# A change to a kernel

A Trainium2 kernel in raw Bass. Each change is traced through the code before it is run; then its result is given, and at the end why.

## The inputs

From the reference program:

~~~python
D_MODEL = 1024
BATCH = 1
SEQ = 256
DEPTH = 2
HGRN_HEADS = 8
HGRN_EXPAND = 128
HGRN_VDIM = 128
HGRN_KEY_WIDTH = HGRN_HEADS * HGRN_EXPAND
HGRN_VAL_WIDTH = HGRN_HEADS * HGRN_VDIM
HGRN_SCALE = HGRN_EXPAND ** -0.5
CHUNK = 64
F_MIN = 1e-6
CONV_CH = D_MODEL
CONV_K = 3
D_FF = 2816
N_EXPERTS = 8
TOP_K = 2
EPS = 1e-6
N_DENSE = (DEPTH + 1) // 2
N_MOE = DEPTH // 2
IN_SPLITS = (HGRN_KEY_WIDTH, HGRN_KEY_WIDTH, HGRN_VAL_WIDTH, HGRN_VAL_WIDTH,
             CONV_CH, CONV_CH, CONV_CH, D_MODEL, D_MODEL)
IN_WIDTH = sum(IN_SPLITS)
DEPTH_2 = 4
N_MIXERS = 3
N_HYENA = (DEPTH_2 + 2) // 3
N_ATTN = (DEPTH_2 + 1) // 3
N_POOL = DEPTH_2 // 3
HY_ORDER = 2
HY_SHORT = 3
HY_EMB = 33
HY_BANDS = (HY_EMB - 1) // 2
HY_FW = 64
HY_INNER = 2
HY_TARGET = 1e-2
HY_FAST_PCT = 0.3
HY_SLOW_PCT = 1.5
HY_MIN_DECAY = math.log(HY_TARGET) / HY_SLOW_PCT
HY_MAX_DECAY = math.log(HY_TARGET) / HY_FAST_PCT
HEAD_DIM = 64
N_HEADS = D_MODEL // HEAD_DIM
N_KV = N_HEADS // 4
WINDOW = 128
def setup_inputs(seed=0):
    out = dict(first_inputs(seed))
    for name, value in second_inputs(seed + 1).items():
        if name != "x":
            out[name + "_2"] = value
    return out
def setup_inputs(seed=0):
    import zlib
    import numpy as np
    out = dict(_drawn_inputs(seed))
    spreads = {}
    factors = {'lower_bounds': 3.55,
     'norm_mix_2': 2.992,
     'hy_b_in_2': 4.079,
     'hy_conv_b_2': 3.91,
     'hy_f_b1_2': 3.917,
     'hy_f_freq_2': 8.0,
     'at_q_gain_2': 8.0,
     'at_k_gain_2': 8.0,
     'at_sink_2': 8.0,
     'pl_b_2': 3.997,
     'pl_scale_2': 38.231,
     'norm_ffn_2': 4.029,
     'hy_b_out_2': 4.496,
     'rel_table_2': 3.459}
    for name, (base, spread) in spreads.items():
        noise = np.random.default_rng([zlib.crc32(name.encode()), seed]).standard_normal(out[name].shape)
        drawn = base * np.exp(spread * noise) if base else spread * noise
        out[name] = jnp.asarray(drawn.astype(out[name].dtype))
    for name, factor in factors.items():
        out[name] = (out[name] * factor).astype(out[name].dtype)
    return out
~~~

## The kernel

This version passes the check below. Parts that the changes do not touch are left out, as marked.

~~~python
import math
from contextlib import ExitStack, nullcontext
import numpy as np
import concourse.bass as bass
from concourse import mybir
F32 = mybir.dt.float32
F32R = mybir.dt.float32r
I32 = mybir.dt.int32
U8 = mybir.dt.uint8
ALU = mybir.AluOpType
ACT = mybir.ActivationFunctionType
AX = mybir.AxisListType
D = 1024
L = 256
T8 = 8
DFF = 2816
CAP = 128
# ... lines 18 to 20 left out
NSPLIT = 4
# ... lines 22 to 33 left out
    at, out = 0, {}
# ... lines 35 to 52 left out
        self.sem, self.when, self.bank_of, self.before = sem, {}, {}, {}
# ... lines 54 to 58 left out
        self.panels = dict.fromkeys(("pe", "act", "dve"), 0)
        self.fed = dict.fromkeys(("act", "dve"), 0)
    def up(self, name, *event):
        self.count[name] += 1
        if event:
            self.when[event] = (self.sem[name], self.count[name])
        return self.sem[name], 1
    def land(self, name, *event):
        self.count[name] += 16
        if event:
            self.when[event] = (self.sem[name], self.count[name])
        return self.sem[name], 16
    def note(self, name, *event):
        self.when[event] = (self.sem[name], self.count[name])
    def at(self, *event):
        assert event in self.when or self.counting, event
        return self.when.get(event) or (None, 0)
    def own(self, name):
        return self.sem[name], self.count[name]
# ... lines 78 to 82 left out
        self.before[group], self.owner[b] = self.owner[b], group
        self.bank_of[group] = b
        return b
    def release(self, *group):
        self.held.discard(self.bank_of[group])
# ... lines 88 to 91 left out
    reciprocal = memset = dma_start = wait_ge = copy_predicated = tensor_reduce = tensor_tensor_scan = op
# ... lines 93 to 101 left out
        self.X = sb("X", [128, T8, L])
        self.HX = sb("HX", [128, 2, T8, L], F32R)
# ... lines 104 to 108 left out
        self.ident = sb("ident", [128, 128])
# ... lines 110 to 113 left out
        self.epst = self.lbt[:, 34:35]
        self.small = sb("small", [128, 256])
        self.qkg = sb("qkg", [128, 2])
        self.hsb = sb("hsb", [128, L])
        self.work = sb("work", [128, WORK])
# ... lines 119 to 126 left out
        self.SELR = rounded("SELR", 8, [128, 2, 2, 128])
        self.HXB = rounded("HXB", 6, [128, 2, T8, L])
        self.rs = sb("rs", [128, L])
        self.rst = self.lbt[:, 32:34]
        self.over = sb("over", [128, 1], I32)
        self.psum = [ctx.enter_context(nc.psum_tensor(f"ps{i}", [128, 512], F32)) for i in range(8)]
        self.sq = self.buf8(11)
        self.wide_rs = self.rs[:, :].unsqueeze(1).to_broadcast([128, 2, L])
    def buf(self, i, n=1):
        return self.work[:, i * BUF:(i + n) * BUF]
    def buf8(self, i):
        return self.buf(i).rearrange("p (t n) -> p t n", t=T8)
    def col(self, name, i=0):
        c = COLS[name] + i
        return self.par[:, c:c + 1]
def kview(w, c0, c1, k0=0, k1=None):
# ... lines 143 to 158 left out
        for part in (1, 0, 2, 4, 6, 5, 7, 3, 8):
# ... lines 160 to 176 left out
    for part in (4, 0, 5, 1, 2, 3):
# ... lines 178 to 191 left out
        for off, kt, n, src in panels[i]:
# ... lines 193 to 214 left out
    hi = m.whi[:, i % NSPLIT, 0:n].bitcast(F32)
# ... lines 216 to 233 left out
def pe_take(e, k, m, *group):
    b = k.bank(*group)
    if k.before[group]:
        e.wait_ge(*k.at("free", *k.before[group]))
    return m.psum[b]
def pe_hold(e, k, m, *group):
    o = pe_take(e, k, m, *group)
    k.held.add(k.bank_of[group])
    return o
def ps(k, m, *group):
    return m.psum[k.bank_of.get(group, 0)]
# ... lines 245 to 255 left out
def pe_gemm(e, k, m, s, name, x, cols, fresh=None, after=None):
    for j in cols:
        i = pe_panel(e, k, m)
        w = weights(m, i, 8, 256)
        o = pe_take(e, k, m, "g", s, name, j)
        pe_weights_still(e, k, o[:, 0:L], w, 0, x, 0, 8, 0, fresh=fresh)
        fresh = None
        pe_weights_still(e, k, o[:, L:2 * L], w, 128, x, 0, 8, 0).then_inc(*k.up("mm", "g", s, name, j))
        k.note("mm", "used", i)
        if after:
            after(j)
# ... lines 267 to 278 left out
def act_rstd(e, k, m, s, rstd):
    e.wait_ge(*k.at("sums", s))
    o = ps(k, m, "sum", s)
    e.activation(rstd, o[:, 0:L], ACT.Ln, bias=m.epst[:, 0:1], scale=1.0 / D).then_inc(*k.up("act", "free", "sum", s))
    e.wait_ge(*k.own("act"))
    e.activation(rstd, rstd, ACT.Exp, scale=-0.5).then_inc(*k.up("act", "rstd", s))
def pe_last_sums(e, k, m, s, whole=True):
    o = pe_take(e, k, m, "sum", s)
    e.wait_ge(*k.at("sq sum", s))
    i = e.matmul(o[:, 0:L], m.ones[:, :], m.sq[:, 0, :], start=True, stop=whole)
    for c in () if whole else (6, 7):
        e.wait_ge(*k.at("sq", s, c))
        i = e.matmul(o[:, 0:L], m.ones[:, :], m.sq[:, c, :], start=False, stop=c == 7)
    i.then_inc(*k.up("mm", "sums", s))
# ... lines 293 to 304 left out
def dve_scale(e, k, m, s, c, h, rstd, gain):
    e.wait_ge(*k.at("rstd", s))
    e.wait_ge(*k.at("x", s, c))
    e.scalar_tensor_tensor(h[:, c, :], m.X[:, c, :], gain(c), rstd, ALU.mult, ALU.mult).then_inc(*k.up("dve", "h", s, c))
def low_part(e, k, m, s, c, h, engine):
    e.wait_ge(*k.at("hh", s, c))
    hi = m.HX[:, 0, c, :].bitcast(F32)
# ... lines 312 to 321 left out
def act_ahead(e, k, m, s, c0, n, nxt):
    if nxt:
        dst, gain = nxt
        for c in range(c0, c0 + n):
            e.wait_ge(*k.at("x", s, c))
            e.activation(dst[:, 0, c, :], m.X[:, c, :], ACT.Copy, scale=gain(c)).then_inc(*k.up("act", "xh", s, c))
    act_square(e, k, m, s, c0, n)
def dve_ahead(e, k, m, s, c0, n, nxt):
    if nxt:
        dst, gain = nxt
        for c in range(c0, c0 + n):
# ... lines 333 to 338 stand in the diff
    o = ps(k, m, "g", s, name, j)[:, :].rearrange("p (a n) -> p a n", a=2)
    e.tensor_tensor(dst.rearrange("p (a n) -> p a n", a=2), o, m.wide_rs, ALU.mult).then_inc(*k.up("dve", "free", "g", s, name, j))
def pool_times_norm(e, k, m, s, name, j, x, *event):
    e.wait_ge(*k.at("free", "g", s, name, j))
    v = x.rearrange("p (a n) -> p a n", a=2)
    e.tensor_tensor(v, v, m.wide_rs, ALU.mult).then_inc(*k.up("pool", *event))
def pe_factors_down(e, k, m, s, last):
    o = pe_take(e, k, m, "down", s)
    e.wait_ge(*k.at("rstd", last))
    e.wait_ge(*k.at("ident"))
    for j in range(2):
        i = e.transpose(o[:, j * 128:j * 128 + 128], m.rs[:, j * 128:j * 128 + 128], m.ident[:, :])
    i.then_inc(*k.up("mm", "down", s))
def act_factors_down(e, k, m, s):
    e.wait_ge(*k.at("down", s))
    o = ps(k, m, "down", s)[:, 0:256].rearrange("p (j n) -> p j n", j=2)
    e.activation(m.rst.unsqueeze(2), o[:, :, 0:1], ACT.Copy).then_inc(*k.up("act", "free", "down", s))
# ... lines 356 to 360 left out
    for c0 in (0, 4):
# ... lines 362 to 393 left out
    l0, l1 = lo[:, 0:8], lo[:, 8:16]
    mx, e0, e1, sm = (m.small[:, 8 * i:8 * i + 8] for i in range(4))
# ... lines 396 to 432 left out
        mm = pe_weights_still(e, k, o[:, L:2 * L], halves[h], 128, m.HX, 0, 4, 4 * h, first=h == 0, final=h == 1)
# ... lines 434 to 436 left out
def pe_hgrn(e, k, m, s, last, l):
# ... lines 438 to 474 left out
    S, G, V = m.buf(7), m.buf(0), m.buf(4)
# ... lines 476 to 487 left out
    def norm_o(j):
        if j == 0:
            for hp in range(4):
                o = pe_take(e, k, m, "on", s, hp)
                e.wait_ge(*k.at("osq", s, hp))
                e.matmul(o[:, :], m.ones[:, :], m.buf(6)[:, hp * 512:hp * 512 + 512], start=True, stop=True).then_inc(
# ... lines 494 to 500 stand in the diff
        e.wait_ge(*k.at("queries", s))
# ... lines 502 to 511 left out
def act_hgrn(e, k, m, panels, s, last, l, nxt):
# ... lines 513 to 538 left out
        e.activation(x, x, ACT.Sigmoid, scale=-1.0).then_inc(*k.up("act", "curve", s, "f", j))
# ... lines 540 to 602 left out
    for j in range(4):
        if j == 1:
# ... lines 605 to 609 left out
            for hp in range(4):
                pv = slice(hp * 512, hp * 512 + 512)
                e.wait_ge(*k.at("free", "on", s, hp))
                e.activation(m.buf(6)[:, pv], m.buf(6)[:, pv], ACT.Exp, scale=-0.5).then_inc(*k.up("act", "ors", s, hp))
        if j in (1, 2):
            for hp in (2 * j - 2, 2 * j - 1):
                e.wait_ge(*k.at("og", s, hp))
                for c in (2 * hp, 2 * hp + 1):
                    act_high(e, k, m, m.OX[:, 0, c, :], m.buf8(2)[:, c, :], "oh", s, c)
        act_panel(e, k, m, panels)
    for j in range(4):
        act_panel(e, k, m, panels)
        e.wait_ge(*k.at("merged", s, j))
        for c in (2 * j, 2 * j + 1):
# ... lines 624 to 629 stand in the diff
        e.wait_ge(*k.at("lb"))
        e.wait_ge(*k.at("curve", s, "f", j))
        for c in (2 * j, 2 * j + 1):
            om, lb = m.lbt[:, 16 + 8 * l + c:17 + 8 * l + c], m.lbt[:, 8 * l + c:8 * l + c + 1]
            e.tensor_scalar(m.buf8(0)[:, c, :], m.buf8(0)[:, c, :], om, lb, ALU.mult, ALU.add).then_inc(*k.up("dve"))
            e.tensor_scalar(m.buf8(2)[:, c, :], m.buf8(2)[:, c, :], om, None, ALU.mult).then_inc(*k.up("dve"))
# ... lines 636 to 716 left out
    for j in range(4):
        ga, gb = m.buf(10)[:, j * 512:j * 512 + 512], m.buf(1)[:, j * 512:j * 512 + 512]
        e.wait_ge(*k.at("g", s, "proj", j))
        e.tensor_tensor(ga, ga, ps(k, m, "g", s, "proj", j)[:, :], ALU.mult).then_inc(*k.up("dve", "free", "g", s, "proj", j))
        e.wait_ge(*k.own("dve"))
        e.tensor_tensor(ga, ga, gb, ALU.add).then_inc(*k.up("dve", "merged", s, j))
        for c in (2 * j, 2 * j + 1):
            e.wait_ge(*k.at("mh", s, c))
            dve_low(e, k, m, m.HX[:, 1, c, :], m.buf8(10)[:, c, :], m.HX[:, 0, c, :], "mx", s, c)
        dve_panel(e, k, m, panels)
    dve_out(e, k, m, panels, s, nxt)
def dve_out(e, k, m, panels, s, nxt):
# ... lines 729 to 734 stand in the diff
def dve_conv(e, k, m, s, l, cs):
    vp = conv_rows(m)
    for c in cs:
        o, cc = m.buf8(5)[:, c, :], m.buf8(6)[:, c, :]
        w1, w2 = (m.col("conv_w", (l * 3 + j) * 8 + c) for j in (1, 2))
        e.wait_ge(*k.at("tap", s, c))
        e.scalar_tensor_tensor(o, vp[:, c, 1:L + 1], w1, o, ALU.mult, ALU.add).then_inc(*k.up("dve"))
        e.wait_ge(*k.own("dve"))
        e.scalar_tensor_tensor(o, vp[:, c, 2:L + 2], w2, o, ALU.mult, ALU.add).then_inc(*k.up("dve"))
        e.wait_ge(*k.own("dve"))
        e.wait_ge(*k.at("normed", s, "c", 3))
        e.tensor_tensor(cc, cc, o, ALU.mult).then_inc(*k.up("dve", "conv", s, c))
# ... lines 747 to 754 left out
    n, lo, up, (pv, gv, qv, kv) = level_views(m, i)
# ... lines 756 to 789 left out
def pe_ffn(e, k, m, s, last, after=None):
# ... lines 791 to 815 left out
def act_ffn(e, k, m, panels, s, last, nxt, after=None, sums=True):
# ... lines 817 to 825 left out
        hi = m.HID[:, 0, 2 * j:2 * j + 2, :]
# ... lines 827 to 830 left out
        for part in range(3):
# ... lines 832 to 840 left out
def dve_ffn(e, k, m, panels, s, last, nxt, after=None):
# ... lines 842 to 853 left out
        hi = m.HID[:, 0, 2 * j:2 * j + 2, :]
# ... lines 855 to 858 left out
        for part in range(3):
# ... lines 860 to 882 left out
        src = ((a["hy_f_b1_2"][f], 0), (a["hy_f_bi_2"][f, 0], 1), (a["hy_f_bi_2"][f, 1], 2), (a["hy_f_freq_2"][f], 3))
# ... lines 884 to 896 left out
def dve_feature(e, k, m, st):
# ... lines 898 to 909 left out
    for c in (C1, C2, C3):
        e.wait_ge(*k.own("dve"))
        e.scalar_tensor_tensor(u, n, -c, u, ALU.mult, ALU.add).then_inc(*k.up("dve"))
# ... lines 913 to 918 left out
def moe_views(m):
    sc = m.buf(9)[:, 1280:1536]
    names = ("lg", "io", "oh1", "oh2", "cand", "tmp", "gates", "msk", "rk")
    v = {n: sc[:, 16 * i:16 * i + 16].rearrange("p (j e) -> p j e", j=2) for i, n in enumerate(names)}
    for i, n in enumerate(("m1", "m2", "i1", "ex", "w1", "w2")):
# ... lines 924 to 929 stand in the diff
    v["Y"] = m.buf(10).rearrange("p (e n) -> p e n", e=2)
    v["sil"] = m.buf(11)[:, 0:1024].rearrange("p (a n) -> p a n", a=2)
    v["hf"] = m.buf(11)[:, 1024:2048].rearrange("p (a n) -> p a n", a=2)
    v["TX"] = [m.HX[:, p].rearrange("p t n -> p (t n)").rearrange("p (j n) -> p j n", j=2) for p in range(2)]
    return v
def twice(x):
    return x.to_broadcast([128, 2, 8])
# ... lines 937 to 959 stand in the diff
    e.matmul(o[:, 8:16], m.ones[:, :], ms[:, 0:8], start=False, stop=True)
    e.matmul(o[:, 16:24], m.ones[:, :], ms[:, 0:8], start=True, stop=False)
    e.matmul(o[:, 16:24], m.ones[:, :], ms[:, 8:16], start=False, stop=True).then_inc(*k.up("mm", "rank", s))
    pe_gather(e, k, m, v, s, 0)
    for x in range(8):
# ... lines 965 to 981 left out
        for j in range(11):
            n = pe_panel(e, k, m)
            wh, wl = weights(m, n, 2, 1024)
            for kk in range(2):
# ... lines 986 to 988 left out
                for c in range(2):
                    cs = slice(c * 512, c * 512 + 512)
# ... lines 991 to 1026 left out
def pe_gather(e, k, m, v, s, p):
    for t in range(8):
        o = pe_take(e, k, m, "ga", s, p, t)
        if t == 0:
            e.wait_ge(*k.at("places", s, p))
            e.wait_ge(*k.at("tx", s))
        for part in range(2):
            for j in range(2):
                i = e.matmul(o[:, part * L:(part + 1) * L], v["TX"][part][:, j, t * 128:t * 128 + 128],
# ... lines 1036 to 1041 stand in the diff
    mm.then_inc(*k.up("mm", "sgt", s, p))
def pe_scatter(e, k, m, v, s, p):
    e.wait_ge(*k.at("y", s, 2 * p + 1))
    e.wait_ge(*k.at("free", "sgt", s, p))
    for c2 in range(4):
        o = pe_take(e, k, m, "back", s, p, c2)
        for c in range(2):
            ch = 2 * c2 + c
            for i in range(2):
# ... lines 1051 to 1068 stand in the diff
    for x in range(8):
        p, i = divmod(x, 2)
        if x == 6:
            act_hyena_loads(e, k, m, a, 0, ("ga", s, 3, 7), ("gt free", s, 2))
# ... lines 1073 to 1099 left out
def act_turn_hidden(e, k, m, s, x, j):
# ... lines 1101 to 1104 left out
    src = ps(k, m, "tr", s, x, j)[:, 0:n].rearrange("p (a n) -> p a n", n=128)
    act_high(e, k, m, m.HT[0][:, 4 * j:4 * j + n // 128, :], src, "hidh", s, x, j)
def act_gather(e, k, m, v, s, p):
    G = m.GT[p % 2]
    for t in range(8):
        e.wait_ge(*k.at("ga", s, p, t))
        if p >= 2 and t == 0:
            e.wait_ge(*k.at("gt free", s, p - 2))
        e.activation(G[:, t, :, :], ps(k, m, "ga", s, p, t)[:, :].rearrange("p (a n) -> p a n", a=2), ACT.Copy).then_inc(
            *k.up("act", "free", "ga", s, p, t))
    k.note("act", "gt", s, p)
    e.wait_ge(*k.at("sgt", s, p))
    if p >= 2:
# ... lines 1118 to 1138 stand in the diff
        e.tensor_reduce(top, v["lg"], AX.X, ALU.max).then_inc(*k.up("dve"))
        e.wait_ge(*k.own("dve"))
        e.tensor_tensor(v["cand"], v["lg"], twice(top), ALU.is_equal).then_inc(*k.up("dve"))
# ... lines 1142 to 1144 left out
        e.tensor_reduce(v["i1"], v["cand"], AX.X, ALU.min).then_inc(*k.up("dve"))
        e.wait_ge(*k.own("dve"))
        e.tensor_tensor(oh, v["io"], twice(v["i1"]), ALU.is_equal).then_inc(*k.up("dve"))
    first_max(v["m1"], v["oh1"])
# ... lines 1149 to 1151 left out
    e.tensor_tensor(v["lg"], v["lg"], v["tmp"], ALU.add).then_inc(*k.up("dve"))
# ... lines 1153 to 1159 stand in the diff
    e.reciprocal(v["w1"], v["w1"]).then_inc(*k.up("dve"))
    e.wait_ge(*k.own("dve"))
    e.tensor_tensor(v["w2"], v["w1"], v["ex"], ALU.mult).then_inc(*k.up("dve"))
    e.wait_ge(*k.own("dve"))
    e.tensor_tensor(v["oh1"], v["oh1"], twice(v["w1"]), ALU.mult).then_inc(*k.up("dve"))
# ... lines 1165 to 1181 stand in the diff
            n = hidden_width(j)
# ... lines 1183 to 1195 left out
            if j == 1 and i == 0 and p > 0:
# ... lines 1197 to 1202 stand in the diff
                dve_turn_hidden(e, k, m, s, x, 5)
    dve_scatter(e, k, m, s, 3)
def dve_turn_hidden(e, k, m, s, x, j):
    e.wait_ge(*k.at("hidh", s, x, j))
    n = hidden_width(j)
    src = ps(k, m, "tr", s, x, j)[:, 0:n].rearrange("p (a n) -> p a n", n=128)
    hi = m.HT[0][:, 4 * j:4 * j + n // 128, :]
    dve_low(e, k, m, m.HT[1][:, 4 * j:4 * j + n // 128, :], src, hi, "free", "tr", s, x, j)
# ... lines 1211 to 1223 stand in the diff
        e.wait_ge(*k.at("back", s, p, c2))
        e.tensor_tensor(x, x, ps(k, m, "back", s, p, c2)[:, :].rearrange("p (a n) -> p a n", a=2), ALU.add).then_inc(
# ... lines 1226 to 1234 stand in the diff
def crowded_weights(m, half, kt):
    return m.buf(5 + half)[:, 0:kt * 256].rearrange("p (k n) -> p k n", k=kt)
def sp_crowded(e, k, m, a):
    for x in range(8):
        panels = a["c_experts"][x]
        for j in range(11):
            for half in range(2):
# ... lines 1242 to 1244 left out
                if j < 10:
                    for k4 in range(2):
                        src = panels[4 * (j // 2) + 2 * half + k4].rearrange("p (k n) -> p k n", k=4)
# ... lines 1248 to 1252 left out
        for j in range(4):
            for n, (k0, k1) in enumerate(((0, 8), (8, 16), (16, 22))):
# ... lines 1255 to 1260 left out
                for k2 in range(k0 // 2, k1 // 2):
                    src = panels[22 + k2].rearrange("p (k n) -> p k n", k=2)
                    e.dma_start(crowded_weights(m, 0, k1 - k0)[:, 2 * k2 - k0:2 * k2 - k0 + 2, :],
                                src[:, :, 256 * j:256 * j + 256]).then_inc(*k.land("o_w1", "o y in", x, j, n))
def pe_crowded(e, k, m):
    gb, hid, so, part = crowded_views(m)
    gates = moe_views(m)["gates"]
    H = m.buf8(7)
    e.wait_ge(*k.at("o gates"))
    for p in range(4):
        for i in range(2):
            for j in range(2):
                ge = gates[:, j, 2 * p + i:2 * p + i + 1].to_broadcast([128, 128])
# ... lines 1274 to 1305 left out
    gb, hid, so, part = crowded_views(m)
# ... lines 1307 to 1315 left out
def dve_crowded(e, k, m):
    gb, hid, so, part = crowded_views(m)
    v = moe_views(m)
    e.tensor_scalar(v["msk"], v["rk"], float(CAP) - 0.5, None, ALU.is_gt).then_inc(*k.up("o_dve"))
    e.wait_ge(*k.own("o_dve"))
    e.tensor_tensor(v["gates"], v["gates"], v["msk"], ALU.mult).then_inc(*k.up("o_dve", "o gates"))
    for x in range(8):
# ... lines 1323 to 1328 left out
        for j in range(4):
            e.wait_ge(*k.at("o y", x, j, 2))
            for c in range(2):
# ... lines 1332 to 1334 left out
                X = m.X[:, 2 * j + c, :]
# ... lines 1336 to 1344 left out
FW, BW, EVEN, ODD, KR, KI = (1, 9), (2, 10), (6, 11), (5, 4), (7, 2), (8, 1)
DECAY = (4, 8)
# ... lines 1347 to 1357 left out
def scale_columns(m, o_):
    return m.lbt[:, 36 + 8 * o_:44 + 8 * o_]
def act_hyena_loads(e, k, m, a, f, *free):
# ... lines 1361 to 1363 left out
    e.dma_start(m.buf(DECAY[f]).rearrange("p (j n) -> p j n", j=2), a["c_decay"]).then_inc(*k.land("hy_in", "hy_in", f))
def act_dft_load(e, k, m, a, s):
    e.dma_start(dft_view(m), a["c_dft"]).then_inc(*k.land("misc_in", "dft", s))
def pe_filters(e, k, m, s, f, o_):
    hs, hb, fw3 = filter_rows(m, f)
    e.wait_ge(*k.at("hy_in", f))
    e.wait_ge(*k.at("sin", 2))
    for d, x in ((0, hs), (1, hb)):
        if d:
            e.wait_ge(*k.at("backward", s))
        for j in range(2):
# ... lines 1375 to 1381 stand in the diff
    e.wait_ge(*k.at("dft", s))
    for o_ in range(2):
# ... lines 1384 to 1393 stand in the diff
            mm = e.matmul(o[:, ch:ch + 1], m.buf(FW[o_])[:, ch * 128:ch * 128 + 128], m.ones[:, 0:1], start=True, stop=True)
        mm.then_inc(*k.up("mm", "l1", s, o_))
def pe_turn_z(e, k, m, s, o_, c):
    z = m.buf8(6)
# ... lines 1398 to 1400 left out
        e.wait_ge(*k.at("z", s, 0, 2 * c + 1))
# ... lines 1402 to 1408 stand in the diff
    e.wait_ge(*k.at("free", "zt", s, o_, 1, c))
    for fr in range(2):
        for part in range(2):
            o = pe_take(e, k, m, "zf", s, o_, fr, c, part)
            for j in range(2):
                mm = e.matmul(o[:, :], dft[:, part, j, fr * 128:fr * 128 + 128],
                              m.buf(0)[:, j * 1024 + c * 512:j * 1024 + c * 512 + 512], start=j == 0, stop=j == 1)
            mm.then_inc(*k.up("mm", "zf", s, o_, fr, c, part))
def pe_back(e, k, m, s, o_, c):
    dft = dft_view(m)
    Y = (m.buf(9), m.buf(10))
    e.wait_ge(*k.at("Y part", s, o_, 2 * c + 1, 1))
    for c2 in (2 * c, 2 * c + 1):
        o = pe_take(e, k, m, "zi", s, o_, c2)
        for i in range(2):
            ch = 2 * c2 + i
            for n4 in range(4):
                fr, part = divmod(n4, 2)
# ... lines 1427 to 1429 left out
def pe_hyena(e, k, m, s, last):
# ... lines 1431 to 1444 left out
    pe_gemm(e, k, m, s, "out", m.HX, range(4), fresh=("zx", s))
def act_absolute(e, k, m, s, o_):
# ... lines 1447 to 1475 stand in the diff
        if o_ == 0:
# ... lines 1477 to 1479 left out
        e.activation(m.buf(0)[:, j * 1024 + c * 512:j * 1024 + c * 512 + 512], ps(k, m, "zt", s, o_, j, c)[:, :],
                     ACT.Copy).then_inc(*k.up("act", "free", "zt", s, o_, j, c))
def act_bias_z(e, k, m, s, f, o_, c):
    z = m.buf8(6)
    e.wait_ge(*k.at("zt", s, o_, 1, c))
    for ch in range(4 * c, 4 * c + 4):
        e.activation(z[:, ch, :], z[:, ch, :], ACT.Copy, scale=m.col("hy_f_bias_2", 16 * f + 8 * o_ + ch)).then_inc(
            *k.up("act", "zb", s, o_, ch))
def act_hyena(e, k, m, a, panels, s, last, f, nxt):
# ... lines 1489 to 1500 left out
    for j in range(12):
# ... lines 1502 to 1511 left out
        for i in range(2):
            c = 2 * j + i
            e.activation(m.buf8(4 + c // 8)[:, c % 8, :], pp[c][:, 0:L], ACT.Identity, bias=m.col("hy_conv_b_2", 24 * f + c),
                         scale=m.col("hy_conv_w_2", 72 * f + c)).then_inc(*k.up("act", "tap", s, c))
# ... lines 1516 to 1529 left out
    dec = m.buf(DECAY[f]).rearrange("p (j n) -> p j n", j=2)
# ... lines 1531 to 1541 left out
    for dst, op, name in ((even, ALU.add, "even"), (odd, ALU.subtract, "odd")):
# ... lines 1543 to 1551 left out
def dve_spectrum(e, k, m, s, o_, c):
    for fr in range(2):
# ... lines 1554 to 1556 left out
        yr, yi, m0, m1 = products(m, n, sl)
# ... lines 1558 to 1573 left out
def dve_back(e, k, m, s, o_, c):
    z, gate, rn = m.buf8(6), m.buf8(4 + o_), scale_columns(m, o_)
    for c2 in (2 * c, 2 * c + 1):
        e.wait_ge(*k.at("zi", s, o_, c2))
        o = ps(k, m, "zi", s, o_, c2)
        for i in range(2):
            ch = 2 * c2 + i
            e.wait_ge(*k.at("zb", s, o_, ch))
            e.scalar_tensor_tensor(z[:, ch, :], o[:, i * L:(i + 1) * L], rn[:, ch:ch + 1], z[:, ch, :], ALU.mult, ALU.add).then_inc(
                *k.up("dve"))
        k.note("dve", "free", "zi", s, o_, c2)
# ... lines 1585 to 1601 stand in the diff
        for i in range(2):
            c = 2 * j + i
            o = m.buf8(4 + c // 8)[:, c % 8, :]
            w = [m.col("hy_conv_w_2", (f * 3 + t) * 24 + c) for t in range(3)]
            e.wait_ge(*k.at("tap", s, c))
            e.scalar_tensor_tensor(o, pp[c][:, 1:L + 1], w[1], o, ALU.mult, ALU.add).then_inc(*k.up("dve"))
            e.wait_ge(*k.own("dve"))
            e.scalar_tensor_tensor(o, pp[c][:, 2:L + 2], w[2], o, ALU.mult, ALU.add).then_inc(*k.up("dve", "cv", s, c))
    for o_ in range(2):
# ... lines 1611 to 1636 left out
    for o_ in range(2):
# ... lines 1638 to 1649 left out
    for o_ in range(2):
# ... lines 1651 to 1769 left out
    mx, neg, den, es = attn_small(m)
# ... lines 1771 to 1782 left out
        e.activation(f, f, ACT.Exp, scale=-0.5).then_inc(*k.up("act", "hrs", s, n))
# ... lines 1784 to 1843 left out
    mx, neg, den, es = attn_small(m)
# ... lines 1845 to 2018 left out
    for c0, c1 in ((0, 4), (4, 6), (6, 7), (7, 8)):
# ... lines 2020 to 2033 left out
def pool_program(e, k, m, a):
# ... lines 2035 to 2038 left out
    pool_sums(e, k, m, "hgrn0")
# ... lines 2040 to 2047 stand in the diff
    pool_hyena(e, k, m, "hy0", "final")
# ... lines 2049 to 2065 left out
def act_program(e, k, m, a, panels):
    act_begin(e, k, m, a, panels)
    act_hgrn(e, k, m, panels, "hgrn0", "x", 0, before_ffn(m, "norm_ffn", 0))
    def features(j):
        if j in FEATURE_TURNS:
            act_feature(e, k, m, FEATURE_TURNS[j])
    def loads(j):
# ... lines 2073 to 2078 stand in the diff
    crowded(e, k, m, act_crowded)
    k.note("o_act", "o end", "o_act")
    act_dft_load(e, k, m, a, "hy0")
    for c in range(4):
        act_square(e, k, m, "moe", 2 * c, 2)
    act_final(e, k, m, "final", "moe")
# ... lines 2085 to 2095 left out
def dve_program(e, k, m, panels):
    dve_begin(e, k, m, panels)
    dve_hgrn(e, k, m, panels, "hgrn0", "x", 0, before_ffn(m, "norm_ffn", 0))
    def features(j):
        if j in FEATURE_TURNS:
# ... lines 2101 to 2107 stand in the diff
    crowded(e, k, m, dve_crowded)
    k.note("o_dve", "o end", "o_dve")
    dve_filters(e, k, m, "hy0", 0, 0)
    dve_final(e, k, m, "final", "moe")
# ... lines 2112 to 2156 left out
        panels = panel_list(a)
# ... lines 2158 to 2198 left out
def constants():
# ... lines 2200 to 2209 left out
    masks = np.zeros((128, 8, 128), np.uint8)
# ... lines 2211 to 2213 left out
    c["c_masks"] = masks
# ... lines 2215 to 2229 stand in the diff
    c["c_z"] = np.ascontiguousarray(z.T)
    t, u = np.arange(L)[None, :], np.arange(L)[:, None]
    windows = np.zeros((L, 4, L), f)
    for i, w in enumerate((2, 4, 8, 16)):
        lo, hi = np.clip(t - w // 2, 0, L), np.clip(t + w // 2 + 1, 0, L)
# ... lines 2235 to 2265 left out
~~~

## The check

Each version is built for the chip and then run in the instruction-level simulator with its race detector on. The run must end, and the outputs must be finite and agree with the reference within bounds. A version can fail by a data race, a semaphore race, a deadlock, NaN or inf, wrong values, a read of memory that it has not written, or a refusal by the build. The simulator fills memory that was never written with NaN and refuses most reads of bytes that still belong to an earlier tile.

## Change 1, to the kernel above

~~~diff
--- before.py
+++ after.py
@@ -333,6 +333,8 @@
             e.wait_ge(*k.at("xh", s, c))
             e.scalar_tensor_tensor(dst[:, 1, c, :], m.X[:, c, :], gain(c), dst[:, 0, c, :].bitcast(F32), ALU.mult, ALU.subtract).then_inc(
                 *k.up("dve", "hx", s, c))
+def routed_rows(m, c):
+    return m.buf8(7)[:, c, :], m.X[:, c, :], m.col("norm_ffn", 8 + c)
 def dve_times_norm(e, k, m, s, last, name, j, dst):
     e.wait_ge(*k.at("g", s, name, j))
     e.wait_ge(*k.at("rstd", last))
@@ -494,7 +496,17 @@
                     *k.up("mm", "on", s, hp))
     pe_gemm(e, k, m, s, "conv", m.CX, range(4), fresh=("cx", s), after=norm_o)
     pe_gemm(e, k, m, s, "proj", m.OX, range(4), fresh=("ox", s))
-    pe_gemm(e, k, m, s, "out", m.HX, range(4), fresh=("mx", s))
+    if l == 1:
+        pe_hold(e, k, m, "route", s)
+    pe_gemm(e, k, m, s, "out", m.HX, range(4), fresh=("mx", s), after=lambda j: pe_route(e, k, m, s, 2 * j - 2) if l and j else None)
+def pe_route(e, k, m, s, c0):
+    o = ps(k, m, "route", s)
+    e.wait_ge(*k.at("router"))
+    for c in (c0, c0 + 1):
+        e.wait_ge(*k.at("xg", s, c))
+        i = e.matmul(o[0:8, 0:L], moe_views(m)["rw"][:, c, :], routed_rows(m, c)[0], start=c == 0, stop=c == 7)
+    if c0 == 6:
+        i.then_inc(*k.up("mm", "route", s))
 def pe_scores(e, k, m, s, i):
     if i == 0:
         e.wait_ge(*k.at("keys", s))
@@ -624,6 +636,10 @@
             act_high(e, k, m, m.HX[:, 0, c, :], m.buf8(10)[:, c, :], "mh", s, c)
     for j in range(4):
         act_panel(e, k, m, panels)
+        if l == 1:
+            dst, x, gain = routed_rows(m, 2 * j)
+            e.wait_ge(*k.at("x", s, 2 * j))
+            e.activation(dst, x, ACT.Copy, scale=gain).then_inc(*k.up("act", "xg", s, 2 * j))
         act_ahead(e, k, m, s, 2 * j, 2, nxt)
 def dve_hgrn(e, k, m, panels, s, last, l, nxt):
     def keys(j):
@@ -729,6 +745,10 @@
     for j in range(4):
         dve_panel(e, k, m, panels)
         dve_add_x(e, k, m, s, "out", j)
+        if s == "hgrn1":
+            dst, x, gain = routed_rows(m, 2 * j + 1)
+            e.wait_ge(*k.at("x", s, 2 * j + 1))
+            e.tensor_scalar(dst, x, gain, None, ALU.mult).then_inc(*k.up("dve", "xg", s, 2 * j + 1))
         if j:
             dve_ahead(e, k, m, s, 2 * j - 2, 2, nxt)
     dve_ahead(e, k, m, s, 6, 2, nxt)
@@ -924,6 +944,7 @@
         v[n] = sc[:, 240 + 2 * i:242 + 2 * i].rearrange("p (j o) -> p j o", o=1)
     v["masks"] = sc[:, 112:128]
     v["rw"] = m.small[:, 128:192].rearrange("p (k e) -> p k e", k=8)
+    v["across"] = m.buf(9)[0:8, 0:L]
     v["iota"], v["upper"] = m.buf(9)[:, 1024:1152], m.buf(9)[:, 1152:1280]
     v["SG"] = m.buf(8)[:, 1536:2048].rearrange("p (j e n) -> p j e n", j=2, e=2)
     v["SGT"] = [m.buf(8)[:, 512 + 512 * i:1024 + 512 * i].rearrange("p (e n) -> p e n", e=2) for i in range(2)]
@@ -937,23 +958,26 @@
 def pe_moe(e, k, m, s, last):
     v = moe_views(m)
     H = m.buf8(7)
-    pe_last_sums(e, k, m, last, False)
-    o = pe_take(e, k, m, "route", s)
-    e.wait_ge(*k.at("moe consts"))
-    for j in range(2):
-        for t in range(8):
-            e.wait_ge(*k.at("h", last, t))
-            i = e.matmul(o[:, 8 * j:8 * j + 8], H[:, t, j * 128:j * 128 + 128], v["rw"][:, t, :], start=t == 0, stop=t == 7)
-    i.then_inc(*k.up("mm", "route", s))
+    pe_route(e, k, m, last, 6)
+    k.release("route", last)
     e.wait_ge(*k.at("ident"))
-    for j in range(2):
-        for c4 in range(2):
+    for c4 in range(2):
+        for j in range(2):
             o = pe_take(e, k, m, "ht", s, j, c4)
             for c in range(4):
+                e.wait_ge(*k.at("xg", last, 4 * c4 + c))
                 i = e.transpose(o[:, c * 128:c * 128 + 128], H[:, 4 * c4 + c, j * 128:j * 128 + 128], m.ident[:, :])
             i.then_inc(*k.up("mm", "ht", s, j, c4))
+    pe_last_sums(e, k, m, last, False)
+    o = pe_take(e, k, m, "logits", s)
+    e.wait_ge(*k.at("logits across", s))
+    for j in range(2):
+        i = e.transpose(o[:, 8 * j:8 * j + 8], v["across"][:, j * 128:j * 128 + 128], m.ident[0:8, 0:8])
+    i.then_inc(*k.up("mm", "logits", s))
+    pe_factors_down(e, k, m, s, last)
     o = pe_take(e, k, m, "rank", s)
     ms, upper = v["masks"], v["upper"]
+    e.wait_ge(*k.at("moe consts"))
     e.wait_ge(*k.at("msk", s))
     e.matmul(o[:, 0:8], upper, ms[:, 0:8], start=True, stop=True)
     e.matmul(o[:, 8:16], upper, ms[:, 8:16], start=True, stop=False)
@@ -1036,6 +1060,7 @@
                              m.SELR[:, j, :, :].rearrange("p e n -> p (e n)"), start=j == 0, stop=j == 1)
         i.then_inc(*k.up("mm", "ga", s, p, t))
     o = pe_take(e, k, m, "sgt", s, p)
+    e.wait_ge(*k.at("gated", s, p))
     for i in range(2):
         for j in range(2):
             mm = e.transpose(o[:, i * L + j * 128:i * L + j * 128 + 128], v["SG"][:, j, i, :], m.ident[:, :])
@@ -1051,18 +1076,23 @@
                 mm = e.matmul(o[:, c * L:(c + 1) * L], v["Y"][:, i, ch * 128:ch * 128 + 128], v["SGT"][p % 2][:, i, :],
                               start=i == 0, stop=i == 1)
         mm.then_inc(*k.up("mm", "back", s, p, c2))
+def act_router_in(e, k, m, a):
+    w = a["router_w"][0].rearrange("(k p) e -> p k e", p=128)
+    e.dma_start(moe_views(m)["rw"], w).then_inc(*k.land("misc_in", "router"))
 def act_moe(e, k, m, a, panels, s, last):
     v = moe_views(m)
     e.wait_ge(*k.at("x", last, 0))
-    e.dma_start(v["rw"], a["router_w"][0].rearrange("(k p) e -> p k e", p=128)).then_inc(*k.land("misc_in"))
     e.dma_start(v["iota"], a["c_iota"][0, :].partition_broadcast(128)).then_inc(*k.land("misc_in"))
     e.dma_start(v["upper"], a["c_upper"]).then_inc(*k.land("misc_in", "moe consts"))
-    act_rstd(e, k, m, last, m.buf(9)[:, 0:L])
-    for j in range(2):
-        for c4 in range(2):
+    e.activation(m.small[:, 192:193], m.epst[:, 0:1], ACT.Ln).then_inc(*k.up("act"))
+    act_rstd(e, k, m, last, m.rs[:, :])
+    act_factors_down(e, k, m, s)
+    e.wait_ge(*k.own("act"))
+    for c4 in range(2):
+        for j in range(2):
             e.wait_ge(*k.at("ht", s, j, c4))
             hi = v["TX"][0][:, j, c4 * 512:c4 * 512 + 512]
-            e.activation(hi, ps(k, m, "ht", s, j, c4)[:, :], ACT.Copy).then_inc(*k.up("act", "txh", s, j, c4))
+            e.activation(hi, ps(k, m, "ht", s, j, c4)[:, :], ACT.Copy, scale=m.rst[:, j:j + 1]).then_inc(*k.up("act", "txh", s, j, c4))
     e.wait_ge(*k.at("ex", s))
     e.activation(v["ex"], v["ex"], ACT.Exp).then_inc(*k.up("act", "exp", s))
     act_gather(e, k, m, v, s, 0)
@@ -1118,21 +1148,13 @@
         e.wait_ge(*k.at("back", s, p - 2, 3))
     e.activation(v["SGT"][p % 2], ps(k, m, "sgt", s, p)[:, :].rearrange("p (e n) -> p e n", e=2), ACT.Copy).then_inc(
         *k.up("act", "free", "sgt", s, p))
-def dve_moe(e, k, m, panels, s, last, gain):
+def dve_moe(e, k, m, panels, s, last):
     v = moe_views(m)
-    H = m.buf8(7)
-    for c in range(T8):
-        dve_scale(e, k, m, last, c, H, m.buf(9)[:, 0:L], gain)
-    for j in range(2):
-        for c4 in range(2):
-            e.wait_ge(*k.at("txh", s, j, c4))
-            cs = slice(c4 * 512, c4 * 512 + 512)
-            hi = v["TX"][0][:, j, cs].bitcast(F32)
-            e.tensor_tensor(v["TX"][1][:, j, cs], ps(k, m, "ht", s, j, c4)[:, :], hi, ALU.subtract).then_inc(
-                *k.up("dve", "free", "ht", s, j, c4))
-    k.note("dve", "tx", s)
-    e.wait_ge(*k.at("route", s))
-    e.tensor_copy(v["lg"], ps(k, m, "route", s)[:, 0:16].rearrange("p (j e) -> p j e", j=2)).then_inc(*k.up("dve", "free", "route", s))
+    e.wait_ge(*k.at("route", last))
+    e.tensor_copy(v["across"], ps(k, m, "route", last)[0:8, 0:L]).then_inc(*k.up("dve", "free", "route", last))
+    k.note("dve", "logits across", s)
+    e.wait_ge(*k.at("logits", s))
+    e.tensor_copy(v["lg"], ps(k, m, "logits", s)[:, 0:16].rearrange("p (j e) -> p j e", j=2)).then_inc(*k.up("dve", "free", "logits", s))
     e.wait_ge(*k.at("numbers", s))
     def first_max(top, oh):
         e.wait_ge(*k.own("dve"))
@@ -1153,7 +1175,26 @@
     first_max(v["m2"], v["oh2"])
     e.wait_ge(*k.own("dve"))
     e.tensor_tensor(v["msk"], v["oh1"], v["oh2"], ALU.add).then_inc(*k.up("dve", "msk", s))
-    e.tensor_tensor(v["ex"], v["m2"], v["m1"], ALU.subtract).then_inc(*k.up("dve", "ex", s))
+    e.tensor_tensor(v["ex"], v["m2"], v["m1"], ALU.subtract).then_inc(*k.up("dve"))
+    e.tensor_scalar(v["rk"], v["msk"], -1000.0, 1000.0, ALU.mult, ALU.add).then_inc(*k.up("dve"))
+    e.wait_ge(*k.at("rank", s))
+    e.wait_ge(*k.own("dve"))
+    o = ps(k, m, "rank", s)
+    e.tensor_tensor(v["rk"], v["rk"], o[:, 0:16].rearrange("p (j e) -> p j e", j=2), ALU.add).then_inc(*k.up("dve"))
+    e.tensor_reduce(v["i1"][:, 0, :], o[:, 16:24], AX.X, ALU.max).then_inc(*k.up("dve", "free", "rank", s))
+    dve_places(e, k, m, v, s, 0)
+    e.tensor_scalar(v["i1"][:, 1, :], v["i1"][:, 0, :], float(CAP), None, ALU.is_gt).then_inc(*k.up("dve"))
+    e.wait_ge(*k.own("dve"))
+    e.tensor_copy(m.over[:, :], v["i1"][:, 1, :]).then_inc(*k.up("dve", "over"))
+    for c4 in range(2):
+        for j in range(2):
+            e.wait_ge(*k.at("txh", s, j, c4))
+            cs = slice(c4 * 512, c4 * 512 + 512)
+            hi = v["TX"][0][:, j, cs].bitcast(F32)
+            e.scalar_tensor_tensor(v["TX"][1][:, j, cs], ps(k, m, "ht", s, j, c4)[:, :], m.rst[:, j:j + 1], hi, ALU.mult, ALU.subtract).then_inc(
+                *k.up("dve", "free", "ht", s, j, c4))
+    k.note("dve", "tx", s)
+    e.tensor_tensor(v["ex"], v["ex"], m.rst.unsqueeze(2), ALU.mult).then_inc(*k.up("dve", "ex", s))
     e.wait_ge(*k.at("exp", s))
     e.tensor_scalar(v["w1"], v["ex"], 1.0, None, ALU.add).then_inc(*k.up("dve"))
     e.wait_ge(*k.own("dve"))
@@ -1165,17 +1206,7 @@
     e.tensor_tensor(v["oh2"], v["oh2"], twice(v["w2"]), ALU.mult).then_inc(*k.up("dve"))
     e.wait_ge(*k.own("dve"))
     e.tensor_tensor(v["gates"], v["oh1"], v["oh2"], ALU.add).then_inc(*k.up("dve"))
-    e.tensor_scalar(v["rk"], v["msk"], -1000.0, 1000.0, ALU.mult, ALU.add).then_inc(*k.up("dve"))
-    e.wait_ge(*k.at("rank", s))
-    e.wait_ge(*k.own("dve"))
-    o = ps(k, m, "rank", s)
-    e.tensor_tensor(v["rk"], v["rk"], o[:, 0:16].rearrange("p (j e) -> p j e", j=2), ALU.add).then_inc(*k.up("dve"))
-    e.tensor_reduce(v["i1"][:, 0, :], o[:, 16:24], AX.X, ALU.max).then_inc(*k.up("dve", "free", "rank", s))
-    e.wait_ge(*k.own("dve"))
-    e.tensor_scalar(v["i1"][:, 1, :], v["i1"][:, 0, :], float(CAP), None, ALU.is_gt).then_inc(*k.up("dve"))
-    e.wait_ge(*k.own("dve"))
-    e.tensor_copy(m.over[:, :], v["i1"][:, 1, :]).then_inc(*k.up("dve", "over"))
-    dve_places(e, k, m, v, s, 0)
+    dve_gated(e, k, m, v, s, 0)
     for x in range(8):
         p, i = divmod(x, 2)
         for j in range(6):
@@ -1197,6 +1228,7 @@
                 dve_scatter(e, k, m, s, p - 1)
             if j == 1 and i == 1 and p < 3:
                 dve_places(e, k, m, v, s, p + 1)
+                dve_gated(e, k, m, v, s, p + 1)
         for j in range(11):
             dve_panel(e, k, m, panels)
             if j == 0:
@@ -1211,13 +1243,20 @@
     k.note("dve", "hid", s, x, j)
 def dve_places(e, k, m, v, s, p):
     if p:
+        e.wait_ge(*k.at("ga", s, p - 1, 7))
+    e.wait_ge(*k.own("dve"))
+    for i in range(2):
+        for j in range(2):
+            rc = v["rk"][:, j, 2 * p + i:2 * p + i + 1]
+            e.tensor_scalar(m.SELR[:, j, i, :], v["iota"], rc, None, ALU.is_equal).then_inc(*k.up("dve", "places", s, p))
+def dve_gated(e, k, m, v, s, p):
+    if p:
         e.wait_ge(*k.at("sgt", s, p - 1))
     e.wait_ge(*k.own("dve"))
     for i in range(2):
         for j in range(2):
             rc, ge = (v[n][:, j, 2 * p + i:2 * p + i + 1] for n in ("rk", "gates"))
-            e.tensor_scalar(m.SELR[:, j, i, :], v["iota"], rc, None, ALU.is_equal).then_inc(*k.up("dve"))
-            e.tensor_scalar(v["SG"][:, j, i, :], v["iota"], rc, ge, ALU.is_equal, ALU.mult).then_inc(*k.up("dve", "places", s, p))
+            e.tensor_scalar(v["SG"][:, j, i, :], v["iota"], rc, ge, ALU.is_equal, ALU.mult).then_inc(*k.up("dve", "gated", s, p))
 def dve_scatter(e, k, m, s, p):
     for c2 in range(4):
         x = m.X[:, 2 * c2:2 * c2 + 2, :]
@@ -1226,9 +1265,15 @@
             *k.up("dve", "free", "back", s, p, c2))
 def pool_numbers(e, k, m, s, last):
     io = moe_views(m)["io"]
-    e.wait_ge(*k.at("rstd", last))
+    e.wait_ge(*k.at("x", last, 0))
     for x in range(8):
         e.memset(io[:, :, x:x + 1], float(x - 16)).then_inc(*k.up("pool", "numbers", s))
+def pool_rows(e, k, m, s, last):
+    e.wait_ge(*k.at("ht", s, 1, 1))
+    e.wait_ge(*k.at("rstd", last))
+    for j in range(4):
+        x = m.buf(7)[:, j * 512:j * 512 + 512].rearrange("p (a n) -> p a n", a=2)
+        e.tensor_tensor(x, x, m.wide_rs, ALU.mult).then_inc(*k.up("pool"))
 def crowded_views(m):
     hid = m.buf(0, 3)[:, 0:22 * L].rearrange("p (t n) -> p t n", n=L)
     return m.buf8(3), hid, m.buf(9)[:, 0:512], m.buf(8)[:, 0:L]
@@ -1375,7 +1420,7 @@
             for c in range(2):
                 o = pe_take(e, k, m, "fil", s, o_, d, j, c)
                 cc = d * 2048 + o_ * 1024 + c * 512
-                e.matmul(o[:, :], x[:, j:L:2], fw3[:, cc:cc + 512], start=True, stop=True).then_inc(
+                e.matmul(o[:, :], x[:, j * 128:j * 128 + 128], fw3[:, cc:cc + 512], start=True, stop=True).then_inc(
                     *k.up("mm", "fil", s, o_, d, j, c))
 def pe_spectra(e, k, m, s, last):
     dft = dft_view(m)
@@ -1384,10 +1429,12 @@
         for part, src in ((0, m.buf(EVEN[o_])), (1, m.buf(ODD[o_]))):
             for c in range(2):
                 e.wait_ge(*k.at("odd" if part else "even", s, o_, c))
-                for j in range(2):
-                    o = pe_take(e, k, m, "spec", s, o_, part, c, j)
-                    e.matmul(o[:, :], dft[:, part, j, 0:128], src[:, j * 1024 + c * 512:j * 1024 + c * 512 + 512],
-                             start=True, stop=True).then_inc(*k.up("mm", "spec", s, o_, part, c, j))
+                for fr in range(2):
+                    o = pe_take(e, k, m, "spec", s, o_, part, fr, c)
+                    for j in range(2):
+                        mm = e.matmul(o[:, :], dft[:, part, j, fr * 128:fr * 128 + 128],
+                                      src[:, j * 1024 + c * 512:j * 1024 + c * 512 + 512], start=j == 0, stop=j == 1)
+                    mm.then_inc(*k.up("mm", "spec", s, o_, part, fr, c))
         o = pe_take(e, k, m, "l1", s, o_)
         e.wait_ge(*k.at("abs", s, o_))
         for ch in range(8):
@@ -1402,7 +1449,7 @@
     for j in range(2):
         o = pe_take(e, k, m, "zt", s, o_, j, c)
         for i in range(4):
-            mm = e.transpose(o[:, i * 128:i * 128 + 128], z[:, 4 * c + i, j:L:2], m.ident[:, :])
+            mm = e.transpose(o[:, i * 128:i * 128 + 128], z[:, 4 * c + i, j * 128:j * 128 + 128], m.ident[:, :])
         mm.then_inc(*k.up("mm", "zt", s, o_, j, c))
 def pe_forward(e, k, m, s, o_, c):
     dft = dft_view(m)
@@ -1447,29 +1494,15 @@
     for b in (FW[o_], BW[o_]):
         e.wait_ge(*k.at("odd", s, o_, 1))
         e.activation(m.buf(b), m.buf(b), ACT.Abs).then_inc(*k.up("act", "absolute", s, b))
-def spectrum_parts(m, o_, part, c):
-    x = m.buf((KI if part else KR)[o_])
-    return x[:, c * 512:c * 512 + 512], x[:, 1024 + c * 512:1536 + c * 512]
 def act_spectrum(e, k, m, s, o_, part):
+    dst = m.buf((KI if part else KR)[o_])
     if o_:
         e.wait_ge(*k.at("l1", s, 0))
     for c in range(2):
-        lower, upper = spectrum_parts(m, o_, part, c)
-        e.wait_ge(*k.at("spec", s, o_, part, c, 1))
-        e.activation(upper, ps(k, m, "spec", s, o_, part, c, 1)[:, :], ACT.Copy).then_inc(*k.up("act", "free", "spec", s, o_, part, c, 1))
-def dve_spectra(e, k, m, s, o_):
-    for part in range(2):
-        for c in range(2):
-            lower, upper = spectrum_parts(m, o_, part, c)
-            e.wait_ge(*k.at("spec", s, o_, part, c, 0))
-            e.wait_ge(*k.at("free", "spec", s, o_, part, c, 1))
-            o = ps(k, m, "spec", s, o_, part, c, 0)[:, :]
-            e.tensor_tensor(lower, o, upper, ALU.add).then_inc(*k.up("dve"))
-            e.wait_ge(*k.own("dve"))
-            if part:
-                e.tensor_tensor(upper, upper, o, ALU.subtract).then_inc(*k.up("dve", "free", "spec", s, o_, part, c, 0))
-            else:
-                e.tensor_tensor(upper, o, upper, ALU.subtract).then_inc(*k.up("dve", "free", "spec", s, o_, part, c, 0))
+        for fr in range(2):
+            e.wait_ge(*k.at("spec", s, o_, part, fr, c))
+            e.activation(dst[:, fr * 1024 + c * 512:fr * 1024 + c * 512 + 512], ps(k, m, "spec", s, o_, part, fr, c)[:, :], ACT.Copy).then_inc(
+                *k.up("act", "free", "spec", s, o_, part, fr, c))
 def act_turn_z(e, k, m, s, f, o_, c):
     for j in range(2):
         e.wait_ge(*k.at("zt", s, o_, j, c))
@@ -1585,17 +1618,13 @@
         e.wait_ge(*k.own("dve"))
         zz = z[:, 2 * c2:2 * c2 + 2, :]
         e.tensor_tensor(zz, zz, gate[:, 2 * c2:2 * c2 + 2, :], ALU.mult).then_inc(*k.up("dve", "z", s, o_, c2))
-def dve_factors_l1(e, k, m, s, o_):
-    e.wait_ge(*k.at("l1", s, o_))
-    e.reciprocal(scale_columns(m, o_), ps(k, m, "l1", s, o_)[:, 0:8]).then_inc(*k.up("dve", "free", "l1", s, o_))
 def dve_hyena(e, k, m, panels, s, last, f, gain, nxt):
     dve_halves(e, k, m, s, last, 0)
     dve_halves(e, k, m, s, last, 1)
-    dve_spectra(e, k, m, s, 0)
     dve_norm_alone(e, k, m, last, m.buf8(0), m.rs[:, :], gain)
-    dve_factors_l1(e, k, m, s, 0)
-    dve_spectra(e, k, m, s, 1)
-    dve_factors_l1(e, k, m, s, 1)
+    for o_ in range(2):
+        e.wait_ge(*k.at("l1", s, o_))
+        e.reciprocal(scale_columns(m, o_), ps(k, m, "l1", s, o_)[:, 0:8]).then_inc(*k.up("dve", "free", "l1", s, o_))
     pp = pads(m)
     for j in range(12):
         dve_panel(e, k, m, panels)
@@ -2040,8 +2069,9 @@
     pool_ffn(e, k, m, "ffn0")
     pool_sums(e, k, m, "ffn0")
     pool_hgrn(e, k, m, "hgrn1")
+    pool_numbers(e, k, m, "moe", "hgrn1")
     pool_sums(e, k, m, "hgrn1", False)
-    pool_numbers(e, k, m, "moe", "hgrn1")
+    pool_rows(e, k, m, "moe", "hgrn1")
     k.note("pool", "places filled", "pool")
     crowded(e, k, m, lambda *args: None)
     pool_backward(e, k, m, "hy0")
@@ -2073,6 +2103,7 @@
         if j == 2:
             act_hyena_loads(e, k, m, a, 1)
     act_ffn(e, k, m, panels, "ffn0", "hgrn0", before_mixer(m, "norm_mix", 1), after=features)
+    act_router_in(e, k, m, a)
     act_hgrn(e, k, m, panels, "hgrn1", "ffn0", 1, None)
     act_moe(e, k, m, a, panels, "moe", "hgrn1")
     k.note("act", "places filled", "act")
@@ -2101,7 +2132,7 @@
             dve_feature(e, k, m, FEATURE_TURNS[j])
     dve_ffn(e, k, m, panels, "ffn0", "hgrn0", before_mixer(m, "norm_mix", 1), after=features)
     dve_hgrn(e, k, m, panels, "hgrn1", "ffn0", 1, None)
-    dve_moe(e, k, m, panels, "moe", "hgrn1", lambda c: m.col("norm_ffn", 8 + c))
+    dve_moe(e, k, m, panels, "moe", "hgrn1")
     for c in range(T8):
         k.note("dve", "x", "moe", c)
     k.note("dve", "places filled", "dve")
@@ -2215,15 +2246,13 @@
     n, k = np.arange(256)[:, None], np.arange(256)[None, :]
     ph = ((2 * k + 1) * n) % 1024 * (2 * np.pi / 1024)
     fc, fs = np.cos(ph), -np.sin(ph)
-    places = np.concatenate([np.arange(0, 256, 2), np.arange(1, 256, 2)])
-    turned = np.concatenate([np.arange(128), np.arange(255, 127, -1)])
-    m = np.stack([fc[places][:, turned], fs[places][:, turned], fc.T[turned] / 256, fs.T[turned] / 256])
+    m = np.stack([fc, fs, fc.T / 256, fs.T / 256])
     c["c_dft"] = np.ascontiguousarray(m.reshape(4, 2, 128, 256).transpose(2, 0, 1, 3).astype(f))
     pos = np.linspace(0.0, 1.0, L, dtype=f)[:, None]
     lo, hi = math.log(1e-2) / 1.5, math.log(1e-2) / 0.3
     deltas = np.abs(np.linspace(lo, hi, D, dtype=f))
     dec = np.exp(-pos * deltas[None, :]).astype(f)
-    c["c_decay"] = np.ascontiguousarray(dec[places].reshape(2, 128, D).transpose(1, 0, 2))
+    c["c_decay"] = np.ascontiguousarray(dec.reshape(2, 128, D).transpose(1, 0, 2))
     fr = np.linspace(1e-4, 15, 16, dtype=f)[None, :]
     ang = (f(2.0 * math.pi / L) * np.arange(L, dtype=f)[:, None]) * fr
     z = np.concatenate([pos, np.cos(ang), -np.sin(ang)], axis=1).astype(f)
~~~

### Trace

1. Diff by hunk.
- `routed_rows`: buf 7 column c, X column c, gain `norm_ffn` 8+c.
- `pe_hgrn`: for l=1 a held bank ("route","hgrn1") and `pe_route` after out gemms 1, 2, 3.
- ACT and DVE out loops: scaled rows into buf 7, events "xg".
- `across` = buf(9)[0:8,0:256].
- `pe_moe`: order becomes route, release, ht, sums, logits, down, rank.
- "places" split into "places" (SELR) and "gated" (SG).
- `act_router_in`: router DMA into small[:,128:192], on misc_in.
- `act_moe`: rstd goes to `m.rs`, factors down, ht copies scaled by rst.
- `dve_moe`: reordered; ex scaled by rst.
- `pool_numbers` waits x 0; `pool_rows` scales buf 7.
- Hyena: even/odd-place half spectrum replaced by the full DFT; tables in natural order.

2. Route product. `matmul(o[0:8, 0:L], rw[:, c, :], rows)` has stationary [128,8], moving [128,256], output [8,256], 1 KiB of a bank. Trips: j=1 gives c 0,1; j=2 gives 2,3; j=3 gives 4,5; `pe_moe` gives 6,7. start holds only at c=0 and stop at c=7. The out gemms run between them. Could their start flag clear these bits? The Trainium skill's PSUM page limits a clear to one 2 KiB bank, and `pe_hold` puts the bank in `held`, so gemms should land elsewhere; the skip itself is in a left-out line of `bank`.

3. Waits of the route product. xg 0 is ACT, after `wait x 0`; xg 1 is DVE, after its own x 1 wait. Both need out gemm 0, and PE asks for them after issuing gemm 1. ACT meets xg 0 before panel j=1 of its loop, DVE xg 1 before its next panel. There is no cycle. For c=7, DVE j=3 writes it after x 7, after gemm 3, and `pe_route(6)` stands after gemm 3.

4. Is buf 7 still in use (S in the mixer)? x 0 follows out gemm 0, which contracts all eight HX tiles, so every "mx" has landed, and proj and conv products before them. The state's readers feed those. The printed chain frees buf 7; the same chain frees buf 9 for `pool_numbers`, whose wait moved from rstd to x 0.

5. Router semaphore. "router" is one value of misc_in; iota and upper land on misc_in later. The DMA page of the Trainium skill warns that two DMAs in flight on one semaphore can fill each other's count. Can iota's increments meet the router wait? ACT issues iota after its loop waited for x 6. x 6 needs out gemm 3, and PE passed `wait router` before gemm 2. So router had landed whole first. An earlier misc_in load still open when the router DMA goes out cannot be judged: those lines are left out. Whether something else writes small[:,128:193] during hgrn1 is also unseen; the printed part uses 0:32.

6. Banks in `pe_moe`. After release the takes are four ht, sum, logits, down, rank: eight for eight banks. DVE frees ht only after rank. Does any take up to rank need an ht bank? In an eight-bank rotation the eighth take is still distinct. The one that meets the route bank waits on "free route", which DVE raises first, right after `wait route`. The fifth onward meet banks freed by earlier DVE or ACT work.

7. Cross-engine order. PE: route, ht, sums, waits "logits across" (noted at DVE's copy), logits, waits rstd, down, waits msk, rank. ACT: rstd after sums, waits down, then ht copies. DVE: across, logits, msk, rank, places, then txh. ACT then waits ex, which DVE raises after tx; DVE waits exp. PE gather 0 waits places and tx; its `sgt` waits gated 0, which DVE raises after exp, while ACT drains "ga". No ring of waits.

8. DVE hazards after removed waits. `i1` reduce was followed by an own wait; now `dve_places` begins with `wait_ge(own)` before SELR, so `rk` and `i1` are complete before reads. The `over` copy keeps its own wait. `ex` is subtracted before two own waits and only then multiplied by rst. iota reaches DVE through rank, since PE waits "moe consts" ahead of rank. DVE reads rst after a txh, which ACT raised after `wait own` past the factors.

9. rs reuse. ACT overwrites `m.rs` after sums of hgrn1; its readers in hgrn1 (times_norm on DVE and Pool, and the transposes of `pe_factors_down` on PE) feed merged rows and so x. `pe_factors_down` waits rstd. rs is equal on all partitions (ones product), so the transpose gives token factors in every column and `[:, :, 0:1]` picks one. rst is lbt 32:34, beside epst at 34.

10. Values. A positive token factor does not alter the arg max; (m2−m1)·rst gives the old exponent. ht scaled by rst equals the former normalised rows; hi and low use the same product. The second maximum adds a mask constant to larger logits; that constant is left out. The logits transpose is [8,128] with ident[0:8,0:8] to [128,8], legal.

11. Second and later pairs. For p+1, `dve_places` waits ga(p,7), last reader of SELR; `dve_gated` waits sgt(p), last reader of SG. Both PE events stand in one gather, so neither is later than the old wait.

12. `pool_rows`. Last ht in the new order is (1,1), and it waits on exactly that plus rstd; the route read of H precedes it on PE. Pool multiplies SBUF by SBUF, each core in its own partitions. The crowded path reads H later; Pool's "places filled" note comes after it. How crowded waits on that note is left out.

13. Hyena. Filter rows, z rows, decay and DFT rows all become natural, and the back tables `fc.T`, `fs.T` lose `turned` as well, so frequencies match. KR/KI keep fr·1024 + c·512. ACT now writes both halves, once in DVE's charge. Does DVE's product see them? PE's zf waits "free zt", a later count on ACT's semaphore, and DVE's product needs zf. For o_=1, bufs 2 and 1 are written after `wait l1 0`, whose product waits "abs".

14. Spectrum banks: ACT frees every "spec"; DVE frees l1 0 after `dve_norm_alone`, the same place relative to the norm as before, without the spec waits. PE's second order cannot block more than earlier.

15. Weighing. No certain fault appears. The riskiest access is the row scaling into buf 7 during the out projection, closed by `e.wait_ge(*k.at("x", s, 2 * j))`; next is the held route bank, closed by `k.held.add` and "free route". What remains is unseen use of `small` and of misc_in. The forecast is that the version passes.

Verdict before the run: it passes the check (chance of passing: 83 in 100).

### Result

The version failed with a data race.

~~~text
RaceCondition: Single-core race (core 0)
READ(work) without proper synchronization with prior op WRITE(work) which is DVE instruction #590, but this READ is only synchronized with DVE instructions through #589.
Prior Instruction I-7975 : DVE TensorTensor wait:S[s_dve]>=589 out=[dt.float32@work_set+19824:[[24592, 128], [1, 16]]] in=[dt.float32@work_set+19744:[[24592, 128], [1, 16]], dt.float32@work_set+19760:[[24592, 128], [1, 16]]] op=AluOpType.add  update:S[s_dve]++1
Current Instruction I-7977 : DVE TensorScalarPtr out=[dt.float32@work_set+19840:[[24592, 128], [1, 16]]] in=[dt.float32@work_set+19824:[[24592, 128], [1, 16]], -1000, 1000] op0=AluOpType.mult reverse0=False op1=AluOpType.add reverse1=False apply_transpose=False is_tensor_scalar_addr=False is_scalar_tensor_tensor=False is_tensor_tensor_scan=False negate_second_output=False  update:S[s_dve]++1
~~~

## Trying a fix

The message says that DVE's I-7977 reads msk while DVE is known to have finished only count 589. The prior instruction, I-7975, waits for 589 and writes msk as count 590. Buf 9 starts at 9·2048, so `sc` starts at 19712; slot 7, msk, lies at 19824 and slot 8, rk, at 19840. I-7977 is therefore the moved `e.tensor_scalar(v["rk"], v["msk"], -1000.0, ...)`. Between them stands only the `ex` subtraction, count 591, with no wait. The change set this off by moving the rk line up from behind the gates work, whose own waits had covered msk. A DVE wait for at least 590 before the read repairs it. `wait_ge(*k.own("dve"))` right before the read asks for 591 and leaves "msk" raised early for PE. The other moved reads already stand behind own waits.

~~~diff
--- before.py
+++ after.py
@@ -1177,4 +1177,5 @@
     e.tensor_tensor(v["msk"], v["oh1"], v["oh2"], ALU.add).then_inc(*k.up("dve", "msk", s))
     e.tensor_tensor(v["ex"], v["m2"], v["m1"], ALU.subtract).then_inc(*k.up("dve"))
+    e.wait_ge(*k.own("dve"))
     e.tensor_scalar(v["rk"], v["msk"], -1000.0, 1000.0, ALU.mult, ALU.add).then_inc(*k.up("dve"))
     e.wait_ge(*k.at("rank", s))
~~~

The wait covers counts 590 and 591, so msk is complete when rk is computed. Both increments come from earlier instructions of the same engine, so the wait cannot deadlock, and it changes no count and no space. What remains is a second fault hidden by the first: the early `SELR` write, the reuse of `across`, the hyena tables, or a left-out user of `small` or misc_in. The printed waits cover the visible ones, so a pass is likely. Chance of passing: 82 in 100.

The patched version passed the check.

The pass confirms that the missing DVE wait was the only fault the check met; the patched version was not run on a chip. The patch cures it. The count it asks for includes the `ex` subtraction, which the rk line does not need, and it takes back nothing of the change. "The other moved reads already stand behind own waits" is too wide: the `TX` reads of `hi` and `m.rst` stand behind the ACT event "txh".

## Why change 1 failed

The deciding rule is that queue order alone does not cover a Vector read of what an earlier Vector instruction wrote. It comes from the message, and the Trainium skill's VectorE page agrees that DRAIN does not make such a read safe. Before the change, the own waits of the gate computation stood between write and read.

Harm on a chip is unclear. In that page's measurements one intervening DVE op removed the stale read, and the `ex` subtraction is such an op. That is a measurement, not a guarantee.

The trace in hindsight. Step 8 went wrong. It checked the waits around `i1`, `rk` and `over`, but never paired the moved reader of `msk` with its new neighbours, although the diff prints them in succession.

The step's assurance that "`rk` and `i1` are complete before reads" looked only at readers after `rk`; the input of `rk` itself went unchecked. Step 7 also passed over the place, checking the cross-engine order "msk, rank" for cycles only. Step 15's "No certain fault appears" rests on that gap.

A smaller miscount stands in step 8. In the failing version `ex` passes three own waits between its subtraction and its scaling, not two: one before the `rk` add, one in `dve_places`, and one before the `over` copy. The patched version adds a fourth. The error does no harm.

To carry over. When a block of Vector instructions is moved earlier, check every operand of its instructions for a completion wait between the last write and the read, since the waits of the block it used to follow no longer cover it. Waits after the moved instruction protect its readers, not its own inputs.
